# A change to a kernel

A Trainium2 kernel in Tile. Each change is traced through the code before it is run; then its result is given, and at the end why.

## The inputs

From the reference program:

~~~python
D_MODEL = 1024
BATCH = 1
SEQ = 512
DEPTH = 2
DEC_BATCH = 8
DEC_SEQ = 4
PAST_LEN = 1024
PAGE_SIZE = 128
N_A_LAYERS = DEPTH // 2
N_B_LAYERS = DEPTH - N_A_LAYERS
SSM_INNER = 2 * D_MODEL
SSM_HEAD_DIM = 64
SSM_HEADS = SSM_INNER // SSM_HEAD_DIM
SSM_GROUPS = 4
SSM_HEADS_PER_GROUP = SSM_HEADS // SSM_GROUPS
SSM_STATE = 128
CONV_WIDTH = 4
CONV_DIM = SSM_INNER + 2 * SSM_GROUPS * SSM_STATE
SSM_CHUNK = 128
SSM_IN_DIM = SSM_INNER + CONV_DIM + SSM_HEADS
ATT_HEAD_DIM = 128
KV_HEADS = D_MODEL // ATT_HEAD_DIM
WINDOWS = (128, 512, 2048)
DILATIONS = (1, 4, 16)
N_DIL_GROUPS = len(WINDOWS)
Q_HEADS = N_DIL_GROUPS * KV_HEADS
Q_WIDTH = Q_HEADS * ATT_HEAD_DIM
ATT_WIDTH = KV_HEADS * ATT_HEAD_DIM
B_IN_DIM = Q_WIDTH + ATT_WIDTH
WINDOW_MAX = max(WINDOWS)
N_BUCKETS = 32
MAX_DISTANCE = WINDOW_MAX
NORM_EPS = 1e-5
NEG_INF = -1e30
kernel_name = "yoco_ssd_dilated_window_step"
_drawn_inputs = setup_inputs
def setup_inputs(seed: int = 0) -> dict:
    key = jax.random.key(seed)
    ks = jax.random.split(key, 24)
    nrm = jax.random.normal
    f32 = jnp.float32
    n_old = min(WINDOW_MAX, PAST_LEN)
    dt0 = jnp.exp(jax.random.uniform(ks[0], (N_A_LAYERS, SSM_HEADS), f32)
                  * (math.log(0.1) - math.log(0.001)) + math.log(0.001))
    return {
        "x_prompt": nrm(ks[1], (BATCH, SEQ, D_MODEL), f32),
        "x_sample": nrm(ks[2], (DEC_BATCH, DEC_SEQ, D_MODEL), f32),
        "state_ssm": 0.5 * nrm(ks[3], (N_A_LAYERS, DEC_BATCH, SSM_HEADS, SSM_HEAD_DIM, SSM_STATE), f32),
        "state_conv": nrm(ks[4], (N_A_LAYERS, DEC_BATCH, CONV_WIDTH - 1, CONV_DIM), f32),
        "cache_kv": nrm(ks[5], (DEC_BATCH, n_old, 2, KV_HEADS, ATT_HEAD_DIM), f32),
        "a_norm": 1.0 + 0.02 * nrm(ks[6], (N_A_LAYERS, D_MODEL), f32),
        "a_w_in": nrm(ks[7], (N_A_LAYERS, D_MODEL, SSM_IN_DIM), f32) * D_MODEL ** -0.5,
        "a_conv_w": nrm(ks[8], (N_A_LAYERS, CONV_WIDTH, CONV_DIM), f32) * CONV_WIDTH ** -0.5,
        "a_conv_b": 0.02 * nrm(ks[9], (N_A_LAYERS, CONV_DIM), f32),
        "a_dt_bias": dt0 + jnp.log(-jnp.expm1(-dt0)),
        "a_A_log": jnp.log(jax.random.uniform(ks[10], (N_A_LAYERS, SSM_HEADS), f32, 1.0, 16.0)),
        "a_D": 1.0 + 0.02 * nrm(ks[11], (N_A_LAYERS, SSM_HEADS), f32),
        "a_gate_norm": 1.0 + 0.02 * nrm(ks[12], (N_A_LAYERS, SSM_INNER), f32),
        "a_w_out": nrm(ks[13], (N_A_LAYERS, SSM_INNER, D_MODEL), f32) * SSM_INNER ** -0.5,
        "rel_bias": 0.5 * nrm(ks[14], (N_BUCKETS, Q_HEADS), f32),
        "kv_norm": 1.0 + 0.02 * nrm(ks[15], (D_MODEL,), f32),
        "w_kv": nrm(ks[16], (D_MODEL, 2 * ATT_WIDTH), f32) * D_MODEL ** -0.5,
        "b_norm": 1.0 + 0.02 * nrm(ks[17], (N_B_LAYERS, D_MODEL), f32),
        "b_w_in": nrm(ks[18], (N_B_LAYERS, D_MODEL, B_IN_DIM), f32) * D_MODEL ** -0.5,
        "b_w_out": nrm(ks[19], (N_B_LAYERS, ATT_WIDTH, D_MODEL), f32) * ATT_WIDTH ** -0.5,
        "final_norm": 1.0 + 0.02 * nrm(ks[20], (D_MODEL,), f32),
    }
def setup_inputs(seed=0):
    import zlib
    import numpy as np
    out = dict(_drawn_inputs(seed))
    spreads = {}
    factors = {'a_D': 5.432, 'a_gate_norm': 4.046, 'kv_norm': 2.857, 'b_norm': 8.0, 'final_norm': 2.95}
    for name, (base, spread) in spreads.items():
        noise = np.random.default_rng([zlib.crc32(name.encode()), seed]).standard_normal(out[name].shape)
        drawn = base * np.exp(spread * noise) if base else spread * noise
        out[name] = __import__('jax').numpy.asarray(drawn.astype(out[name].dtype))
    for name, factor in factors.items():
        out[name] = (out[name] * factor).astype(out[name].dtype)
    return out
~~~

## The kernel

This version passes the check below. Parts that the changes do not touch are left out, as marked.

~~~python
import math
from contextlib import ExitStack
import numpy as np
import concourse.bacc as bacc
import concourse.bass as bass
import concourse.tile as tile
from concourse import mybir
from concourse._compat import with_exitstack
from concourse.masks import make_identity
F32 = mybir.dt.float32
F32R = mybir.dt.float32r
AF = mybir.ActivationFunctionType
ALU = mybir.AluOpType
AX = mybir.AxisListType
D = 1024
SEQ = 512
NB = 8
TS = 4
T = SEQ + NB * TS
HA = 256
HB = T - HA
KD = D // 128
# ... lines 23 to 27 left out
CONV = 3072
NCT = CONV // 128
ATH = 8
PAST = 1024
NU = 640
SK = NU + TS
V0N = 32 * 63
V1N = 160
VN = V0N + 2 * V1N
# ... lines 37 to 49 stand in the diff
def _bucket(dist):
    n = np.maximum(dist, 0)
    nf = np.maximum(n, 1).astype(np.float32)
    large = 16 + (np.log(nf / np.float32(16.0)) / np.float32(math.log(2048 / 16)) * np.float32(16.0)).astype(np.int32)
    return np.where(n < 16, n, np.minimum(large, 31))
def _one_hot(dist, valid):
    oh = np.zeros((33, dist.size), np.float32)
    d = np.where(valid, dist, 0).reshape(-1)
    v = valid.reshape(-1)
    col = np.arange(d.size)
    oh[_bucket(d)[v], col[v]] = 1.0
# ... lines 61 to 65 left out
def _bias_one_hots():
    r = np.arange(4)[:, None, None, None]
    pb = np.arange(2)[None, :, None, None]
    rk = np.arange(4)[None, None, :, None]
    x = np.arange(63)[None, None, None, :]
    d0 = 4 * (31 - x) + (r - rk) + 128 * (1 - pb)
# ... lines 72 to 79 left out
    for dil, nw in ((1, 128), (4, 128), (16, 128)):
        for t in range(TS):
            dd = PAST + t - pos
            smp.append(_one_hot(dd, (dd >= 0) & (dd % dil == 0) & (dd // dil <= nw)))
    return np.concatenate(parts, 1), np.stack(smp, 1)
def _consts():
# ... lines 86 to 98 left out
    for c, lo in ((0, (row >= 8) & (row < 12)), (2, (row >= 4) & (row < 8)), (4, np.arange(128) >= 33)):
        hl[:, c] = lo
        hl[:, c + 1] = 1 - 2 * lo
# ... lines 102 to 104 left out
def tile_yoco_step(
    ctx: ExitStack,
    tc: tile.TileContext,
    xT, w_in, w_dt, w_out, wkv, wb, wo, gains, convp, dconst, dskip, sconv, s0, ck, cv,
    rel, ohp, ohs, cst, seg,
    yT, kvT, convT, ssmP, ssmS,
):
    nc = tc.nc
    dma = nc.sync.dma_start
# ... lines 114 to 117 left out
    hold = tc.keep_in_program_order
    def mm(*a, **k):
        pin(nc.tensor.matmul(*a, **k))
    def transpose(*a):
        pin(nc.tensor.transpose(*a))
    const = ctx.enter_context(tc.tile_pool(name="const", bufs=1))
    slab = ctx.enter_context(tc.tile_pool(name="slab", bufs=SLAB))
    wpool = ctx.enter_context(tc.tile_pool(name="wpool", bufs=2))
    psum = ctx.enter_context(tc.tile_pool(name="psum", bufs=1, space=bass.MemoryType.PSUM))
    dram = ctx.enter_context(tc.tile_pool(name="dram", bufs=1, space=bass.MemoryType.DRAM))
    def half(name, dt=F32, shape=(128, 4, T)):
        return slab.tile(list(shape), dt, name=name, tag="s")
    def pj(name, cols=512):
        return psum.tile([128, cols], F32, name=name, tag="pj", bufs=3)
    def pss(name, shape=(128, 512)):
        return psum.tile(list(shape), F32, name=name, tag="ss", bufs=5)
    def f32(ap):
# ... lines 135 to 143 stand in the diff
    ones = const.tile([128, 128], F32, name="ones")
    nc.vector.memset(ones, 1.0)
    inv = const.tile([128, 2], F32, name="inv")
    nc.vector.memset(inv[:, 0:1], 1.0 / D)
    nc.vector.memset(inv[:, 1:2], 0.25 / INNER)
    inv_d, inv_i = inv[:, 0:1], inv[:, 1:2]
    epst = const.tile([128, 1], F32, name="epst")
    nc.vector.memset(epst, EPS)
    warm = const.tile([128, 1], F32, name="warm")
    nc.scalar.activation(warm, epst, AF.Sqrt)
    csts = const.tile([128, 166], F32, name="csts")
    nc.gpsimd.dma_start(csts, cst)
    tri, smask, sel, hls = csts[:, 0:128], csts[:, 128:144], csts[:, 144:160], csts[:, 160:166]
    def fetch_w(src):
        raw = wpool.tile([128, 8, 128], F32, name="wraw", bufs=3)
        dma(raw, src)
        return raw
    def split_w(raw, both=None, lo_eng=nc.vector, fixed=False):
        if both is None:
            hi = wpool.tile([128, 8, 128], F32R, name="whi", bufs=2)
            lo = wpool.tile([128, 8, 128], F32R, name="wlo", bufs=2)
        else:
            hi, lo = both[:, 0], both[:, 1]
        a = nc.scalar.activation(hi, raw, AF.Copy)
        b = lo_eng.tensor_tensor(lo, raw, f32(hi), op=ALU.subtract)
        if fixed:
            hold(a)
            hold(b)
        return hi, lo
    def load_w(src, both=None, lo_eng=nc.vector):
        raw = fetch_w(src)
        with tc.high_priority():
            return split_w(raw, both, lo_eng)
    def hi_lo_rows(out, src, c, rows=128):
        nc.scalar.activation(out, src, AF.Copy, scale=hls[0:rows, c + 1:c + 2])
        nc.vector.scalar_tensor_tensor(out, src, hls[0:rows, c:c + 1], f32(out), op0=ALU.mult, op1=ALU.add)
# ... lines 180 to 182 left out
    def proj_steps(p, ws, act_h, act_l, c0, c1, k0=0, k1=None):
        n = len(ws) * 8
        o = p[:, 0:c1 - c0]
        for k in range(k0, n if k1 is None else k1):
            hi, lo = ws[k // 8]
            ah, al = act_h[k // 4][:, k % 4, c0:c1], act_l[k // 4][:, k % 4, c0:c1]
            mm(o, hi[:, k % 8, :], ah, start=k == 0, stop=False)
            yield
            mm(o, hi[:, k % 8, :], al, start=False, stop=False)
            yield
            mm(o, lo[:, k % 8, :], ah, start=False, stop=k == n - 1)
            yield
    def full(*a, **k):
        for _ in proj_steps(*a, **k):
            pass
    BLK = (0, 128, 256, 384, T - 128)
    def ms_add(ms, sq, inv, first, last):
        for b, c0 in enumerate(BLK):
            mm(ms[:, b:b + 1], sq[:, c0:c0 + 128], inv, start=first and b == 0, stop=last, skip_group_check=True)
    def rstd_of(ms):
        sd = const.tile([128, 5], F32, name="sd", bufs=2)
        nc.scalar.activation(sd, ms[:, 0:5], AF.Sqrt, bias=epst)
        nc.vector.reciprocal(sd, sd)
        dgl = half("dg", shape=(128, 4, 136))
# ... lines 207 to 211 left out
        ra, rb = pss("ra"), pss("rb")
        mm(ra.rearrange("p (a b) -> p a b", a=4), ones, dg, start=True, stop=True)
        mm(rb[:, 0:32].rearrange("p (a b) -> p a b", a=4), ones, dl, start=True, stop=True)
        rs = const.tile([128, T], F32, name="rstd", tag="rstd", bufs=2)
        nc.scalar.copy(rs[:, 0:SEQ], ra)
        nc.vector.tensor_copy(rs[:, SEQ:T], rb[:, 0:32])
        return rs
    def rstd_fin(ms, n, b0s, dg, scale=1.0, later=False, keep=lambda ins: ins):
        nb = len(b0s)
        sd = const.tile([128, 5], F32, name="sd", bufs=2)
        keep(nc.scalar.activation(sd[:, 0:nb], ms[:, 0:nb], AF.Sqrt, bias=epst, scale=scale))
        keep(nc.vector.reciprocal(sd[:, 0:nb], sd[:, 0:nb]))
        for b, b0 in enumerate(b0s):
            w = min(128, n - 128 * b)
            keep(nc.vector.tensor_scalar(dg[:, 128 * b:128 * b + w], ident[:, 128 - w:128], sd[:, b:b + 1], None,
                                         op0=ALU.mult))
        def spread():
            rp = pss("rp")
            mm(rp[:, 0:n], ones, dg[:, 0:n], start=True, stop=True)
            return rp
        return spread if later else spread()
    h1d = dram.tile([128, KD, T], F32, name="h1d")
# ... lines 234 to 240 left out
    vnd = dram.tile([NB, TS, ATH, 128], F32, name="vnd")
    def dap(t, off, ap):
        a = t[:]
        return bass.AP(tensor=a.tensor, offset=a.offset + off, ap=ap)
    actx = ExitStack()
    wk = actx.enter_context(tc.tile_pool(name="wk_a", bufs=2))
    ac = actx.enter_context(tc.tile_pool(name="ac", bufs=1))
    def tt(name, cols=T):
        return wk.tile([128, cols], F32, name=name, tag="t", bufs=4)
# ... lines 250 to 258 stand in the diff
    dma(dcs, dconst)
    tm = half("tm").rearrange("p a b -> p (a b)")
    segm = tm[:, 0:136]
    dma(segm, seg)
    cvp = ac.tile([128, NCT, 5], F32, name="cvp")
    dma(cvp, convp)
    scv = ac.tile([128, NCT, NB, 3], F32, name="scv")
    dma(scv, sconv)
    dsk = ac.tile([128, 16], F32, name="dsk")
    dma(dsk, dskip)
    cvo = ac.tile([128, NCT, 27], F32, name="cvo")
    sqx = [half("sqx0"), half("sqx1")]
    def x_square(i, c0, c1):
        hold(nc.scalar.activation(sqx[i][:, :, c0:c1], x_t[i][:, :, c0:c1], AF.Square))
    def x_sum(i, c0, c1):
        sq = sqx[i][:, :, c0:c1]
        hold(nc.vector.tensor_tensor(sq[:, 0:2], sq[:, 0:2], sq[:, 2:4], op=ALU.add))
        hold(nc.vector.tensor_tensor(sq[:, 0], sq[:, 0], sq[:, 1], op=ALU.add))
    def x_means(ms, i, c0, c1, one=False):
        n = c1 - c0
        b0s = [min(128 * b, n - 128) for b in range((n + 127) // 128)]
        for b, b0 in enumerate(b0s):
# ... lines 281 to 341 stand in the diff
    dec = ac.tile([128, 12, NH], F32, name="dec")
    nega = ac.tile([128, 1], F32, name="nega")
    dp = [None]
    def dt_proj():
        dp[0] = pss("dp")
        for k in range(KD):
            for j in range(4):
                xk = x_t[k // 4][:, k % 4, :]
                o = dp[0][32 * j:32 * j + 32]
                mm(o[:, 0:128], wd[:, k, :], xk[:, 128 * j:128 * j + 128], start=k == 0, stop=False, skip_group_check=True)
                mm(o[:, 128:136], wd[:, k, :], xk[:, SEQ + 8 * j:SEQ + 8 * j + 8], start=False, stop=k == KD - 1,
                   skip_group_check=True)
    def dt_chain():
        nc.vector.tensor_scalar(t0, dp[0][:, 0:136], dcs[:, 0:1], None, op0=ALU.add)
        nc.vector.scalar_tensor_tensor(t1, t0, -1.0, t0, op0=ALU.mult, op1=ALU.min)
        nc.scalar.activation(t2, t1, AF.Exp)
        tc.keep_in_program_order(nc.scalar.activation(nega, dcs[:, 1:2], AF.Exp))
        nc.vector.tensor_scalar(t3, t2, 1.0, None, op0=ALU.add)
        nc.scalar.activation(t1, t3, AF.Ln)
        nc.vector.tensor_scalar(t3, t3, -1.0, 1e-30, op0=ALU.add, op1=ALU.max)
        nc.vector.reciprocal(t3, t3)
        nc.vector.tensor_tensor(t1, t1, t2, op=ALU.mult)
        nc.vector.tensor_tensor(t1, t1, t3, op=ALU.mult)
        nc.vector.tensor_scalar(t3, t2, -0.5, 1.0, op0=ALU.mult, op1=ALU.add)
        nc.vector.tensor_tensor(t3, t3, t2, op=ALU.mult)
        nc.vector.tensor_tensor(t1, t1, t3, op=ALU.max)
        nc.vector.scalar_tensor_tensor(t0, t0, 0.0, t1, op0=ALU.max, op1=ALU.add)
        nc.vector.tensor_scalar(t1, t0, nega, -1.0, op0=ALU.mult, op1=ALU.mult)
        nc.vector.tensor_tensor_scan(t2, segm, t1, 0.0, op0=ALU.mult, op1=ALU.add)
        nc.scalar.activation(t3, t2, AF.Exp)
        for c0, n, w in ((0, 1, 128), (128, 2, TS)):
            v = t2[:, c0:c0 + n * w].rearrange("p (n w) -> p n w", w=w)
            o = t4[:, c0:c0 + n * w].rearrange("p (n w) -> p n w", w=w)
            nc.vector.tensor_tensor(o, v[:, :, w - 1:w].to_broadcast([128, n, w]), v, op=ALU.subtract)
        nc.scalar.activation(t4, t4, AF.Exp)
        nc.vector.tensor_tensor(t4, t4, t0, op=ALU.mult)
        dma(acd, t2[:, 0:128])
        dma(ecd, t3[:, 0:128])
        for j in range(4):
            rows = slice(32 * j, 32 * j + 32)
            dma(asd[:, 8 * j:8 * j + 8], t2[rows, 128:136])
            dma(esd[:, 8 * j:8 * j + 8], t3[rows, 128:136])
            dma(dap(eld, (4 + 2 * j) * NH, [[1, NH], [NH, 2]]), t3[rows, 131:136:4])
        dma(dap(eld, 0, [[1, 128], [1, 1]]), t3[:, 127:128])
        dma(dec, dap(eld, 0, [[0, 128], [1, 12 * NH]]))
        nc.gpsimd.memset(pads, 0.0)
        for i, s in enumerate((t2, t0, t4)):
            for r in range(2):
                thrice(pads[:, i, 64 * r:64 * r + 64].rearrange("p (b c) -> p b c", c=32), s[:, 128:136])
    def tok_transposes():
        tp = pss("tp", (128, 4, 128))
        for i, s in enumerate((t2, t0, t4)):
            transpose(tp[:, i, :], s[:, 0:128], ident)
        nc.scalar.copy(tok[:, 0:4].rearrange("p c i h -> p i c h"), tp[:, 0:3].rearrange("p i (c h) -> p i c h", h=NH))
        yield
        tq = pss("tq", (128, 4, 128))
        for i in range(3):
            transpose(tq[:, i, :], pads[:, i, :], ident)
        for r in range(2):
            rows = slice(64 * r, 64 * r + 64)
            tv = tq[rows, 0:3].rearrange("p i (q r h) -> p i q r h", r=2, h=NH)[:, :, :, r, :]
# ... lines 403 to 415 stand in the diff
        o = tt("co", n)
        nc.scalar.activation(o, cb[:, 0:n], AF.Identity, scale=cvp[:, ti, 0:1], bias=cvp[:, ti, 4:5])
        for k in range(1, 4):
            nc.vector.scalar_tensor_tensor(o, cb[:, k:k + n], cvp[:, ti, k:k + 1], o, op0=ALU.mult, op1=ALU.add)
        th = cb[:, 0:n]
        nc.scalar.activation(th, o, AF.Tanh)
        nc.vector.scalar_tensor_tensor(out[:, 0:SEQ], th[:, 0:SEQ], 1.0, o[:, 0:SEQ], op0=ALU.add, op1=ALU.mult)
        nc.vector.scalar_tensor_tensor(out[:, SEQ:T].rearrange("p (b c) -> p b c", c=TS), samp(th), 1.0, samp(o),
                                       op0=ALU.add, op1=ALU.mult)
    def samp(a):
        v = a[:, SEQ + 3:SEQ + 4]
        return bass.AP(tensor=v.tensor, offset=v.offset, ap=[v.ap[0], [7, NB], [1, TS]])
    def bc(ap, n):
        return ap[:, :, None].to_broadcast([ap.shape[0], ap.shape[1], n])
    BT, CT = half("BT"), half("CT")
    v_t = [None] * 4
# ... lines 432 to 438 stand in the diff
            xs_t[ti // 4] = half("xs")
        return xs_t[ti // 4][:, ti % 4, :]
    def conv_tile(ti, w):
# ... lines 442 to 448 stand in the diff
            uz_t[g] = half("uz")
        th = tt("zth")
# ... lines 451 to 459 stand in the diff
    def gate_skip(g):
        v, xs = v_t[g], xs_t[g]
        for i in range(4):
            vi = v[:, i, :]
            nc.vector.scalar_tensor_tensor(vi, xs[:, i, :], dsk[:, 4 * g + i:4 * g + i + 1], vi, op0=ALU.mult, op1=ALU.add)
        v_done.add(g)
        for i in range(z_done.get(g, 0)):
            gate_mul_a(g, i)
    def gate_mul_a(g, i):
        vi, uz = v_t[g][:, i, :], uz_t[g][:, i, :]
        last = g == 3
        (nc.vector if last else nc.gpsimd).tensor_tensor(vi, vi, uz, op=ALU.mult)
# ... lines 472 to 474 left out
        sq = tt("sq")
        nc.scalar.activation(sq, vi, AF.Square)
        if last and i == 3:
            sq_last.append(sq)
        else:
            nc.gpsimd.tensor_tensor(ssq, ssq, sq, op=ALU.add)
    sq_last = []
    grp = {}
    def ssm_chunk(g, c):
        if c == 0:
            v_t[g] = half("v")
# ... lines 486 to 490 left out
        dma(m_t, dap(acd, (32 * c + 8 * g) * 128, [[0, 128], [128, 8], [1, 128]]))
        for h in range(8):
            nc.scalar.activation(m_t[:, h, :], m_t[:, h, :], AF.Relu, scale=-1.0,
                                 bias=tok[:, c, 0, 8 * g + h:8 * g + h + 1])
        nc.scalar.activation(m_t, m_t, AF.Exp, scale=-1.0)
        cbp = pss("cbp")
        transpose(cbp[:, 128:256], BT[:, g, cc], ident)
        mm(cbp[:, 0:128], BT[:, g, cc], CT[:, g, cc], start=True, stop=True)
        xp = pss("xp", (128, 4, 128))
# ... lines 500 to 502 left out
        nc.scalar.copy(bt, cbp[:, 128:256])
# ... lines 504 to 512 left out
        if c:
            ea = wk.tile([128, 4, 128], F32, name="ea", bufs=1)
            for s in range(2):
                dma(ea[64 * s:64 * s + 64], dap(ecd, (32 * c + 8 * g + s) * 128, [[0, 64], [256, 4], [1, 128]]))
        yield
        csp = pss("csp", (128, 8, HP))
        mm(csp.rearrange("p a b -> p (a b)"), bt, xdd.rearrange("p a b -> p (a b)"), start=True, stop=True)
        st = G["st"]
        sn = wk.tile([128, 8, HP], F32, name="st")
        if c:
            nc.gpsimd.tensor_tensor(sn, st, bc(dec[:, c, hs], HP), op=ALU.mult)
            nc.vector.tensor_tensor(sn, csp, sn, op=ALU.add)
            yo = pss("yo", (128, 4, 128))
            for i in range(4):
                mm(yo[:, i, :], st[:, 2 * i:2 * i + 2, :].rearrange("p a b -> p (a b)"), CT[:, g, cc],
                   start=True, stop=True)
            nc.vector.tensor_tensor(ea, yo, ea, op=ALU.mult)
        else:
            nc.scalar.copy(sn, csp)
        G["st"] = sn
        yd = pss("yd", (128, 4, 128))
        for i in range(4):
            for s in range(2):
                mm(yd[64 * s:64 * s + 64, i, :], xdt[:, 2 * i + s, :], m_t[:, 2 * i + s, :], start=True, stop=True)
        if c == 0:
            nc.scalar.copy(v[:, :, cc], yd)
        else:
            nc.vector.tensor_tensor(v[:, :, cc], yd, ea, op=ALU.add)
        if c == 3:
            nc.scalar.dma_start(ssmP[:, 512 * g:512 * g + 512], sn.rearrange("p a b -> p (a b)"))
    def ssm_quad(g, q):
        xs, v, G = xs_t[g], v_t[g], grp[g]
        hs = slice(8 * g, 8 * g + 8)
        if q == 0:
# ... lines 547 to 554 left out
            dma(as_, dap(asd, 8 * g * 32, [[0, 128], [32, 8], [1, 32]]))
            es = wk.tile([128, 4, 32], F32, name="es", bufs=1)
            for s in range(2):
                dma(es[64 * s:64 * s + 64], dap(esd, (8 * g + s) * 32, [[0, 64], [64, 4], [1, 32]]))
# ... lines 559 to 562 left out
        for jp in range(2):
            s_t.append(wk.tile([128, 2, 512], F32, name="s0", bufs=2))
            dma(s_t[jp], s0[g, :, 4 * q + 2 * jp:4 * q + 2 * jp + 2, :])
# ... lines 566 to 570 left out
        cbp = pss("cbp")
        transpose(cbp[:, 128:256], bq, ident)
        mm(cbp[:, 0:16], bq, CT[:, g, SEQ + 16 * q:SEQ + 16 * q + 16], start=True, stop=True)
        xp = pss("xp", (128, 4, 128))
        for i in range(4):
            transpose(xp[:, i, :], xpd[:, i].rearrange("p a b -> p (a b)"), ident)
        yo = pss("yos")
        for j in range(4):
            mm(yo[32 * j:32 * j + 32, :], cp[:, q, j, :], s_t[j // 2][:, j % 2, :], start=True, stop=True)
        bt = wk.tile([128, 128], F32R, name="btr", bufs=1)
        hi_lo_rows(bt, cbp[:, 128:256], 0)
        cbm = wk.tile([128, 16], F32, name="cbs")
        with tc.high_priority():
            nc.vector.tensor_tensor(cbm, cbp[:, 0:16], smask, op=ALU.mult)
        yos = wk.tile([128, 512], F32, name="yos", bufs=1)
        nc.scalar.copy(yos, yo)
        xph = xp.rearrange("p a (h d) -> p (a h) d", d=HP)
        xdt = wk.tile([128, 8, HP], F32, name="xdt", tag="xd", bufs=3)
        with tc.high_priority():
            nc.vector.tensor_tensor(xdt, xph, bc(tok[:, 4 + q, 1, hs], HP), op=ALU.mult)
        xdd = wk.tile([128, 8, HP], F32, name="xdd", tag="xd", bufs=3)
        with tc.high_priority():
# ... lines 593 to 595 left out
        ms = wk.tile([128, 8, 16], F32, name="ms")
        nc.vector.tensor_tensor(ms, as_[:, :, sq_], bc(tok[:, 4 + q, 0, hs], 16), op=ALU.subtract)
        nc.vector.tensor_scalar(ms, ms, 0.0, None, op0=ALU.min)
        nc.scalar.activation(ms, ms, AF.Exp)
        nc.vector.tensor_tensor(ms, ms, cbm[:, None, :].to_broadcast([128, 8, 16]), op=ALU.mult)
# ... lines 601 to 604 left out
        yds = pss("yds", (128, 4, 16))
        for i in range(4):
            for s in range(2):
                mm(yds[64 * s:64 * s + 64, i, :], xdt[:, 2 * i + s, :], ms[:, 2 * i + s, :], start=True, stop=True)
        yot = pss("yot", (128, 4, 4, 32))
# ... lines 610 to 615 left out
        nc.vector.tensor_tensor(v[:, :, SEQ + 16 * q:SEQ + 16 * q + 16], yds,
                                tmp.rearrange("p i j t -> p i (j t)"), op=ALU.add)
        def update(j):
            up = pss("up", (128, 8, HP))
            mm(up.rearrange("p a b -> p (a b)"), bt[32 * j:32 * j + 32, :],
               xr[32 * j:32 * j + 32].rearrange("p a b -> p (a b)"), start=True, stop=True)
            sv = s_t[j // 2][:, j % 2, :].rearrange("p (a b) -> p a b", b=HP)
            nc.vector.tensor_tensor(sv, up, sv, op=ALU.add)
# ... lines 624 to 626 left out
            update(j)
        yield
        update(3)
    def v_split(g, i):
        gg = g_gate[:, 4 * g + i:4 * g + i + 1]
        if i == 0:
            v_h[g], v_l[g] = half("vh", F32R), half("vl", F32R)
        nc.scalar.activation(v_h[g][:, i, :], v_t[g][:, i, :], AF.Copy, scale=gg)
        nc.vector.scalar_tensor_tensor(v_l[g][:, i, :], v_t[g][:, i, :], gg, f32(v_h[g][:, i, :]),
# ... lines 636 to 644 stand in the diff
                nxt = load_w(w_in[i + 1])
            yield from (conv_tile if kind == "x" else z_tile)(t, w)
            if kind == "x" and t == 3:
                yield from tok_transposes()
            if kind == "z" and t in (13, 14):
                for j in range(4):
                    v_split(t - 13, j)
    def run(n):
        for _ in range(n):
            if next(fill, 0) == 0:
# ... lines 655 to 675 stand in the diff
        if u < len(units):
            live.append(units[u][0](*units[u][1]))
            next(live[u])
        run(pace // 2)
        if u:
            next(live[u - 1], 0)
            run(pace - pace // 2)
            next(live[u - 1], 0)
            if u == len(units):
                run(10000)
            if u % 6 == 0:
                gate_skip(u // 6 - 1)
        else:
            run(pace - pace // 2)
    run(10000)
    dma(convT, cvo)
# ... lines 692 to 694 left out
    ms = pss("ms")
    actx.close()
    bctx = ExitStack()
    wk = bctx.enter_context(tc.tile_pool(name="wk_b", bufs=2))
# ... lines 699 to 703 left out
    h_h = [half("hh0", F32R), half("hh1", F32R)]
    h_l = [half("hl0", F32R), half("hl1", F32R)]
    hss = wk.tile([128, T], F32, name="hss", bufs=1)
    sqs = [None]
    def h1_tile(m, pa, pb):
        xk = wk.tile([128, T], F32, name="xk", bufs=2)
        dma(xk, xT[:, m, :])
        hm = h1[m // 4][:, m % 4, :]
        nc.vector.tensor_tensor(blk(hm[:, 0:HA], 2), perm(pa[:, 0:HA], 2), perm(rs_v[:, 0:HA], 2), op=ALU.mult)
        nc.vector.tensor_tensor(blk(hm[:, HA:SEQ], 2), perm(pb[:, 0:SEQ - HA], 2), perm(rs_v[:, HA:SEQ], 2), op=ALU.mult)
        nc.vector.tensor_tensor(hm[:, SEQ:T], pb[:, SEQ - HA:HB], rs_v[:, SEQ:T], op=ALU.mult)
        nc.vector.tensor_tensor(blk(hm[:, 0:SEQ], 4), blk(hm[:, 0:SEQ], 4), perm(xk[:, 0:SEQ], 4), op=ALU.add)
        nc.vector.tensor_tensor(hm[:, SEQ:T], hm[:, SEQ:T], xk[:, SEQ:T], op=ALU.add)
        hh, hl = h_h[m // 4][:, m % 4, :], h_l[m // 4][:, m % 4, :]
        nc.scalar.activation(hh, hm, AF.Copy, scale=g_kv[:, m:m + 1])
        nc.vector.scalar_tensor_tensor(hl, hm, g_kv[:, m:m + 1], f32(hh), op0=ALU.mult, op1=ALU.subtract)
# ... lines 720 to 724 left out
        if m < KD - 1:
            nc.gpsimd.tensor_tensor(hss, hss, sq, op=ALU.add)
        sqs[0] = sq
    def load_out(m):
        return [load_w(w_out[m, :, 0:8, :]), load_w(w_out[m, :, 8:16, :])]
    def bias_tables():
        rl = wk.tile([66, 96], F32, name="rl", tag="tv", bufs=1)
        relt = wk.tile([66, 96], F32R, name="relt", bufs=1)
        for i in range(2):
            dma(rl[33 * i:33 * i + 33, :], rel.rearrange("p a b -> p (a b)"))
# ... lines 735 to 748 left out
        nxt = fetch(0)
        yield
        for q in range(8):
            oh, nxt = nxt, fetch(q + 1)
            if q < 2:
                ov = wk.tile([32, VN // 2], F32, name="ov", tag="tv", bufs=1)
                c = 0
                while c < VN // 2:
# ... lines 757 to 759 left out
                    bp_ = pss("bvp")
                    mm(bp_[0:32, 0:n], relt[:, g, :], oh[:, c:c + n], start=True, stop=True)
# ... lines 762 to 764 left out
                dma(bvd[:, :, q * (VN // 2):(q + 1) * (VN // 2)], ov[0:8, None, :].to_broadcast([8, 32, VN // 2]))
# ... lines 766 to 768 left out
            for i in range(2):
                b0, b1 = pss("bs0"), pss("bs1")
                mm(b0[0:32, 0:512], relt[:, g, :], oh[:, i, 0:512], start=True, stop=True)
                mm(b1[0:32, 0:SK - 512], relt[:, g, :], oh[:, i, 512:SK], start=True, stop=True)
                nc.vector.tensor_copy(bsr[:, i, 0:512], b0[0:32])
                nc.scalar.copy(bsr[:, i, 512:SK], b1[0:32, 0:SK - 512])
                yield
            dma(bsd[:, g, t:t + 2, :], bsr[0:8])
    tables = bias_tables()
    nxt = load_out(0)
    prev = None
    for m in range(KD):
        w = nxt
        pa, pb = pj("pa"), pj("pb")
        if m == 0:
            full(pa, w, v_h, v_l, 0, HA, 0, 12)
            full(pb, w, v_h, v_l, HA, T, 0, 12)
            full(pa, w, v_h, v_l, 0, HA, 12, 15)
            full(pb, w, v_h, v_l, HA, T, 12, 15)
            ms_add(ms, ssq, inv_i, True, False)
            ms_add(ms, sq_last[0], inv_i, False, True)
            full(pa, w, v_h, v_l, 0, HA, 15)
            full(pb, w, v_h, v_l, HA, T, 15)
            nxt = load_out(1)
            prev = pa, pb
            continue
        if m == 1:
            full(pa, w, v_h, v_l, 0, HA, 0, 5)
            rs_v = rstd_of(ms)
            h1_tile(0, *prev)
            full(pa, w, v_h, v_l, 0, HA, 5)
        else:
            full(pa, w, v_h, v_l, 0, HA)
        if m + 1 < KD:
            nxt = load_out(m + 1)
        full(pb, w, v_h, v_l, HA, T)
        h1_tile(m, pa, pb)
        next(tables, 0)
    KT = [half("kt0"), half("kt1")]
    Vb = [half("vb0", shape=(128, 4, 4, 128)), half("vb1", shape=(128, 4, 4, 128))]
    Vr = [half("vr0", shape=(128, 4, 4, 128)), half("vr1", shape=(128, 4, 4, 128))]
    vsn = wk.tile([32, ATH, 128], F32, name="vsn", bufs=1)
    def v_out(h, pa, pb):
        vt = wk.tile([128, T], F32, name="vt", bufs=3)
        nc.vector.tensor_tensor(vt[:, 0:HA], pa[:, 0:HA], rs_h[:, 0:HA], op=ALU.mult)
        nc.vector.tensor_tensor(vt[:, HA:T], pb[:, 0:HB], rs_h[:, HA:T], op=ALU.mult)
        dma(kvT[:, 8 + h, :], vt)
        yield
        vp = pss("vp", (128, 4, 128))
        vsp = pss("vsp")
# ... lines 819 to 821 left out
        nc.scalar.copy(Vb[h // 4][:, :, h % 4, :], vp)
        nc.scalar.copy(vsn[:, h, :], vsp[0:32, 0:128])
# ... lines 824 to 830 left out
    def k_out(h, pa, pb):
        kt = KT[h // 4][:, h % 4, :]
        nc.vector.tensor_tensor(kt[:, 0:HA], pa[:, 0:HA], rs_h[:, 0:HA], op=ALU.mult)
        nc.vector.tensor_tensor(kt[:, HA:T], pb[:, 0:HB], rs_h[:, HA:T], op=ALU.mult)
        dma(kvT[:, h, :], kt)
        yield
    order = [(v_out, h, 8 + h) for h in range(ATH)] + [(k_out, h, h) for h in range(ATH)]
    nxt = load_w(wkv[8])
    prev = iter(())
    for i, (f, h, wi) in enumerate(order):
        w = [nxt]
        pa, pb = pj("pa"), pj("pb")
        if i == 0:
            full(pa, w, h_h, h_l, 0, HA, 0, 7)
            nxt = load_w(wkv[order[1][2]])
            full(pb, w, h_h, h_l, HA, T, 0, 7)
            full(pa, w, h_h, h_l, 0, HA, 7)
            ms = pss("ms")
            ms_add(ms, hss, inv_d, True, False)
            ms_add(ms, sqs[0], inv_d, False, True)
            full(pb, w, h_h, h_l, HA, T, 7)
            prev = pa, pb
            continue
        if i == 1:
            full(pa, w, h_h, h_l, 0, HA, 0, 5)
            rs_h = rstd_of(ms)
            prev = v_out(0, *prev)
            next(prev)
            full(pa, w, h_h, h_l, 0, HA, 5)
        else:
            full(pa, w, h_h, h_l, 0, HA, 0, 5)
            next(prev, 0)
            full(pa, w, h_h, h_l, 0, HA, 5)
        if i + 1 < len(order):
            nxt = load_w(wkv[order[i + 1][2]])
        full(pb, w, h_h, h_l, HA, T, 0, 4)
        next(prev, 0)
        next(tables, 0)
        full(pb, w, h_h, h_l, HA, T, 4)
        if i == 1:
            next(prev, 0)
        prev = f(h, pa, pb)
# ... lines 873 to 877 left out
        if i == 8:
            dma(vnd[:].rearrange("b t h d -> (b t) h d"), vsn)
    b_h, b_l = [half("bh0", F32R)], [half("bl0", F32R)]
    b_h.append(half("bh1", F32R))
    b_l.append(half("bl1", F32R))
    for k in range(KD):
# ... lines 884 to 887 left out
        nc.scalar.activation(hh, tmp, AF.Copy)
        nc.vector.tensor_tensor(hl, tmp, f32(hh), op=ALU.subtract)
    for i in range(2):
        dma(h1d[:, 4 * i:4 * i + 4, :], h1[i])
    bctx.close()
    bctx = ExitStack()
    wk = bctx.enter_context(tc.tile_pool(name="wk_d", bufs=2))
    y_t = [half("y0"), half("y1")]
    o_s = half("os", shape=(128, 2, ATH, 128))
    lse = wk.tile([128, 16], F32, name="lse", bufs=1)
    lsm = wk.tile([128, 16], F32, name="lsm", bufs=1)
    u_s = wk.tile([128, ATH, NB * TS], F32, name="us", bufs=1)
    y_s = wk.tile([128, ATH, NB * TS], F32, name="ys", bufs=1)
    qpad = [wk.tile([128, NB, 32], F32, name=f"qpad{i}", bufs=1) for i in range(2)]
# ... lines 902 to 904 left out
    scale = 1.0 / math.sqrt(128.0)
    qp_t = {}
    y_h, y_l = [None, None], [None, None]
    def q_proj(h, g, w):
# ... lines 909 to 911 left out
        pa, pb = pj("pa"), pj("pb")
        yield from proj_steps(pa, [w], b_h, b_l, 0, HA)
        nc.scalar.activation(qp[:, g, 0:HA], pa[:, 0:HA], AF.Copy, scale=scale)
        yield from proj_steps(pb, [w], b_h, b_l, HA, T)
        nc.scalar.activation(qp[:, g, HA:SEQ], pb[:, 0:SEQ - HA], AF.Copy, scale=scale)
# ... lines 917 to 920 left out
        for c0, c1 in ((HA, T), (0, HA)):
# ... lines 922 to 935 left out
    def gate_mul(h, c0=0, c1=SEQ):
# ... lines 937 to 959 left out
    def attend(h, n):
# ... lines 961 to 969 left out
        k0 = max(0, n - 1) * 128
# ... lines 971 to 1005 left out
        nc.scalar.activation(on, pv, AF.Copy, scale=mx[:, 3:4])
# ... lines 1007 to 1024 left out
    def sample(h, q):
# ... lines 1026 to 1054 left out
        for jp in range(2):
            vc.append(wk.tile([128, 2, 5, 128], F32, name="vc", bufs=2))
            dma(vc[jp], cv[h, q, :, 2 * jp:2 * jp + 2, :, :])
        yield
        w1, w2 = pss("w1", (128, 4, 128)), pss("w2", (128, 2, 128))
# ... lines 1060 to 1128 left out
    def filler():
        nxt = load_w(wb[tiles[0][2]])
        for i, (f, a, _) in enumerate(tiles):
            w = nxt
            if i + 1 < len(tiles):
                nxt = load_w(wb[tiles[i + 1][2]])
            yield from f(*a, w)
        yield from out_proj()
    def out_proj():
# ... lines 1138 to 1147 left out
        def norm_sum(part, c0, c1):
            n = c1 - c0
            b0s = (0, 128, n - 128) if n > 256 else (0, 128)
            ms = pss("ms")
# ... lines 1152 to 1156 left out
        def norm_mul(sums, part, c0, c1):
            ms, n, b0s = sums
            rs = rstd_fin(ms, n, b0s, dgs[part])
# ... lines 1160 to 1165 left out
        for part, (c0, c1) in enumerate(parts):
            n = c1 - c0
            acc = accs[part]
            for m in range(KD):
# ... lines 1170 to 1172 left out
                if part and m == 0:
                    sums = norm_sum(0, *parts[0])
# ... lines 1175 to 1184 left out
    def run(n):
        for _ in range(n):
            if next(fill, 0) == 0:
                return
# ... lines 1189 to 1243 left out
        "w_in": wtiles(wa[:, :5120], KD)[order],
# ... lines 1245 to 1286 left out
def kernel(**inputs):
# ... lines 1288 to 1290 left out
    ins = [nc.dram_tensor(k, arrays[k].shape, mybir.dt.from_np(arrays[k].dtype), kind="ExternalInput").ap() for k in _IN]
# ... lines 1292 to 1296 left out
~~~

## The check

Each version is built for the chip and then run in the instruction-level simulator with its race detector on. The run must end, and the outputs must be finite and agree with the reference within bounds. A version can fail by a data race, a semaphore race, a deadlock, NaN or inf, wrong values, a read of memory that it has not written, or a refusal by the build. The simulator fills memory that was never written with NaN and refuses most reads of bytes that still belong to an earlier tile. Tile gives a tile its slot at its first write; tiles of one tag take their slots in the order in which the code first writes them, while other ready work may be reordered; a deadlock over slots is found when the kernel is built. The race detector takes semaphore waits and drains, with what follows from them, as order. Queue order serves between TensorE's matmuls and transposes, except in the row-tile case below; on another engine it does not order a compute instruction's write after an earlier compute instruction's read, whatever the distance. It also counts as data races, when nothing orders them, two engines on one PSUM bank and 32-partition quadrant, reads included; two matmuls from different row tiles of one tiling mode into one bank and quadrant; and two Pool instructions in which different Q7 cores both read or both write the same 16 partitions, the cores being counted from each operand's start partition. A wait on an engine's compute instruction covers its earlier compute instructions. Most reads of SBUF or PSUM bytes last written under another tensor's name are refused, padding included.

## Change 1, to the kernel above

~~~diff
--- before.py
+++ after.py
@@ -37,13 +37,15 @@
 EPS = 1e-5
 NEG = -1e30
 SLAB = 13
-Z_AT = {1: range(0, 4), 2: range(4, 6), 3: range(6, 16)}
+Z_AT = {1: range(2, 4), 2: range(4, 6), 3: range(6, 16)}
 IN_ORDER = []
 for _g in range(4):
     IN_ORDER += [("x", 16 + _g), ("x", 20 + _g)] + [("x", 4 * _g + _i) for _i in range(4)]
+    if _g == 0:
+        IN_ORDER[3:3] = [("z", 0), ("z", 1)]
     IN_ORDER += [("z", _i) for _i in Z_AT.get(_g, ())]
 OCN = 1
-POOL_A = (0, 1, 2)
+POOL_A = (0, 1, 2, 3)
 POOL_B = (0, 1, 2)
 PRO, OFF, PACE = 7, 14, (72, 62, 64, 44)
 LA, FA, FB = 2, 14, 15
@@ -135,9 +137,8 @@
         return ap.bitcast(F32)
     x_t = [half("x0"), half("x1")]
     gn = const.tile([128, 56], F32, name="gn")
-    for i in range(2):
-        dma(x_t[i][:, :, 0:HA], xT[:, 4 * i:4 * i + 4, 0:HA])
     dma(gn, gains)
+    dma(x_t[0][:, :, 0:HA], xT[:, 0:4, 0:HA])
     g_a, g_gate, g_kv, g_b, g_f = gn[:, 0:8], gn[:, 8:24], gn[:, 24:32], gn[:, 32:40], gn[:, 40:48]
     ident = const.tile([128, 128], F32, name="ident")
     make_identity(nc, ident)
@@ -250,9 +251,11 @@
     x_h = [half("xh0", F32R), half("xh1", F32R)]
     x_l = [half("xl0", F32R), half("xl1", F32R)]
     w_raw = [fetch_w(w_in[0])]
+    dma(x_t[1][:, :, 0:HA], xT[:, 4:8, 0:HA])
+    w_raw.append(fetch_w(w_in[1]))
     for i in range(2):
         dma(x_t[i][:, :, HA:T], xT[:, 4 * i:4 * i + 4, HA:T])
-    w_raw += [fetch_w(w_in[1]), fetch_w(w_in[2])]
+    w_raw.append(fetch_w(w_in[2]))
     wd = wk.tile([128, 8, 32], F32, name="wd", bufs=1)
     dma(wd, w_dt)
     dcs = ac.tile([128, 2], F32, name="dcs")
@@ -281,61 +284,110 @@
             mm(ms[:, b:b + 1], sqx[i][:, 0, c0 + b0:c0 + b0 + 128], inv_d, start=i + b == 0, stop=one or i == 1,
                skip_group_check=True)
         return ms, n, b0s
-    def x_mul(k, c0, c1, rs):
-        xk = x_t[k // 4][:, k % 4, c0:c1]
-        hold(nc.vector.scalar_tensor_tensor(xk, xk, g_a[:, k:k + 1], rs[:, 0:c1 - c0], op0=ALU.mult, op1=ALU.mult))
-        hold(nc.scalar.activation(x_h[k // 4][:, k % 4, c0:c1], xk, AF.Copy))
-    def x_low(k, c0, c1, eng):
-        i, k = k // 4, k % 4
-        hold(eng.tensor_tensor(x_l[i][:, k, c0:c1], x_t[i][:, k, c0:c1], f32(x_h[i][:, k, c0:c1]), op=ALU.subtract))
+    def evac(o, p, rs):
+        if rs is None:
+            nc.scalar.copy(o, p)
+        else:
+            hold(nc.vector.tensor_tensor(o, p, rs, op=ALU.mult))
+    def by_row(t, c0):
+        return t[:, c0:c0 + NB * TS].rearrange("p (b c) -> p b c", c=TS)
+    def conv_in(ti, pa, rs=None):
+        cb = tt("cb", 3 + SEQ + NB * 7)
+        cs = cb[:, 3 + SEQ:].rearrange("p (b c) -> p b c", c=7)
+        nc.gpsimd.memset(cb[:, 0:3], 0.0)
+        nc.gpsimd.tensor_copy(cs[:, :, 0:3], scv[:, ti])
+        evac(cb[:, 3:3 + HA], pa[:, 0:HA], None if rs is None else rs[:, 0:HA])
+        return cb, cs
+    def conv_in2(cbs, pb, rs=None):
+        cb, cs = cbs
+        evac(cb[:, 3 + HA:3 + SEQ], pb[:, 0:SEQ - HA], None if rs is None else rs[:, HA:SEQ])
+        evac(cs[:, :, 3:7], by_row(pb, SEQ - HA), None if rs is None else by_row(rs, SEQ))
+    first = [16, 20, 0]
+    def part(t, k, c0, c1):
+        return t[k // 4][:, k % 4, c0:c1]
+    def raw_high(k0, k1, c0, c1):
+        for k in range(k0, k1):
+            hold(nc.scalar.activation(part(x_h, k, c0, c1), part(x_t, k, c0, c1), AF.Copy, scale=g_a[:, k:k + 1]))
+    def raw_low(k0, k1, c0, c1):
+        for k in range(k0, k1):
+            hold(nc.vector.scalar_tensor_tensor(part(x_l, k, c0, c1), part(x_t, k, c0, c1), g_a[:, k:k + 1],
+                                                f32(part(x_h, k, c0, c1)), op0=ALU.mult, op1=ALU.subtract))
+    def x_mul(k0, k1, c0, c1):
+        for k in range(k0, k1):
+            xk = part(x_t, k, c0, c1)
+            hold(nc.vector.scalar_tensor_tensor(xk, xk, g_a[:, k:k + 1], rs_x[:, c0:c1], op0=ALU.mult, op1=ALU.mult))
+    def x_high(c0, c1):
+        for k in range(KD):
+            hold(nc.scalar.activation(part(x_h, k, c0, c1), part(x_t, k, c0, c1), AF.Copy))
+    def x_low(c0, c1, pool):
+        for k in range(KD):
+            hold((nc.gpsimd if k in pool else nc.vector).tensor_tensor(
+                part(x_l, k, c0, c1), part(x_t, k, c0, c1), f32(part(x_h, k, c0, c1)), op=ALU.subtract))
+    def passes(p, w, c0, c1, one=True, two=True, low_last=False):
+        hi, lo = w
+        o = p[:, 0:c1 - c0]
+        second, third = ((lo, x_h), (hi, x_l)) if low_last else ((hi, x_l), (lo, x_h))
+        for k in range(KD if one else 0):
+            mm(o, hi[:, k, :], part(x_h, k, c0, c1), start=k == 0, stop=False)
+            mm(o, second[0][:, k, :], part(second[1], k, c0, c1), start=False, stop=False)
+        for k in range(KD if two else 0):
+            mm(o, third[0][:, k, :], part(third[1], k, c0, c1), start=False, stop=k == KD - 1)
+    def sums_of(c0, c1):
+        ms = pss("ms")
+        for i in range(2):
+            sums = x_means(ms, i, c0, c1)
+        return sums
+    dga, dgb = tt("dgx"), tt("dgx")
+    rs_x = const.tile([128, T], F32, name="rstd", tag="rstd", bufs=2)
     pinned[0] = True
-    ms = pss("ms")
+    raw_high(0, 4, 0, HA)
+    w_first = [split_w(w_raw[0], None, nc.gpsimd, True)]
+    raw_high(4, 8, 0, HA)
+    raw_low(0, 8, 0, HA)
     for i in range(2):
         x_square(i, 0, HA)
         x_sum(i, 0, HA)
-        sums = x_means(ms, i, 0, HA)
-    w_first = [split_w(w_raw[0], None, nc.gpsimd, True)]
-    rpa = rstd_fin(*sums, tt("dgx"), later=True, keep=hold)
+    w_first.append(split_w(w_raw[1], None, nc.gpsimd, True))
+    pp = [pj("pa"), pj("pb"), pj("pa")]
+    passes(pp[0], w_first[0], 0, HA)
     x_square(0, HA, T)
+    rpa = rstd_fin(*sums_of(0, HA), dga, later=True, keep=hold)
+    raw_high(0, 4, HA, T)
+    raw_low(0, 4, HA, T)
+    w_first.append(split_w(w_raw[2], half("w2", F32R, (128, 2, 8, 128)), nc.gpsimd, True))
+    passes(pp[1], w_first[1], 0, HA)
+    hold(nc.scalar.copy(rs_x[:, 0:HA], rpa()[:, 0:HA]))
+    x_square(1, HA, T)
+    raw_high(4, 8, HA, T)
+    passes(pp[2], w_first[2], 0, HA)
+    cbs = [conv_in(first[i], pp[i], rs_x) for i in range(2)]
     x_sum(0, HA, T)
-    x_square(1, HA, T)
-    rpa = rpa()
-    pp = [pj("pa"), pj("pb"), pj("pa")]
-    def x_part(c0, c1, rs, pool, between=lambda: None):
-        for k in range(KD):
-            x_mul(k, c0, c1, rs)
-        between()
-        for k in range(KD):
-            x_low(k, c0, c1, nc.gpsimd if k in pool else nc.vector)
-    def passes(p, w, c0, c1, hi_only, do_first=True, do_last=True):
-        hi, lo = w
-        o = p[:, 0:c1 - c0]
-        if do_first:
-            for k in range(KD):
-                mm(o, hi[:, k, :], x_h[k // 4][:, k % 4, c0:c1], start=k == 0, stop=False)
-                mm(o, *((hi[:, k, :], x_l[k // 4][:, k % 4, c0:c1]) if hi_only else
-                        (lo[:, k, :], x_h[k // 4][:, k % 4, c0:c1])), start=False, stop=False)
-        if do_last:
-            for k in range(KD):
-                mm(o, *((lo[:, k, :], x_h[k // 4][:, k % 4, c0:c1]) if hi_only else
-                        (hi[:, k, :], x_l[k // 4][:, k % 4, c0:c1])), start=False, stop=k == KD - 1)
-    def w_second():
-        w_first.append(split_w(w_raw[1], None, nc.gpsimd, True))
-        w_first.append(split_w(w_raw[2], half("w2", F32R, (128, 2, 8, 128)), nc.gpsimd, True))
-    x_part(0, HA, rpa, POOL_A)
-    w_second()
+    raw_low(4, 8, HA, T)
     x_sum(1, HA, T)
-    ms = pss("ms")
-    x_means(ms, 0, HA, T)
-    passes(pp[0], w_first[0], 0, HA, False)
-    sums = x_means(ms, 1, HA, T)
-    rpb = rstd_fin(*sums, tt("dgx"), later=True, keep=hold)
-    passes(pp[1], w_first[1], 0, HA, True, True, False)
-    rpb = rpb()
-    passes(pp[1], w_first[1], 0, HA, True, False, True)
-    x_part(HA, T, rpb, POOL_B)
+    x_mul(0, 2, 0, HA)
     hold(nc.gpsimd.tensor_scalar(cvp, cvp, 0.5, None, op0=ALU.mult))
     hold(nc.gpsimd.tensor_scalar(g_gate, g_gate, 0.5, None, op0=ALU.mult))
+    w_more = [split_w(fetch_w(w_in[3]), None, nc.gpsimd, True)]
+    pb0 = pss("pb0")
+    passes(pb0, w_first[0], HA, T, True, False)
+    rpb = rstd_fin(*sums_of(HA, T), dgb, later=True, keep=hold)
+    hold(nc.scalar.activation(warm, epst, AF.Tanh))
+    passes(pb0, w_first[0], HA, T, False, True)
+    hold(nc.scalar.copy(rs_x[:, HA:T], rpb()[:, 0:HB]))
+    x_mul(2, 8, 0, HA)
+    conv_in2(cbs[0], pb0, rs_x)
+    cbs.append(conv_in(first[2], pp[2], rs_x))
+    x_high(0, HA)
+    x_mul(0, 8, HA, T)
+    pb1 = pj("pb")
+    passes(pb1, w_first[1], HA, T)
+    conv_in2(cbs[1], pb1, rs_x)
+    x_low(0, HA, POOL_A)
+    w_more.append(split_w(fetch_w(w_in[4]), None, nc.gpsimd, True))
+    pb2 = pj("pb")
+    passes(pb2, w_first[2], HA, T)
+    x_high(HA, T)
+    x_low(HA, T, POOL_B)
     t0, t1, t2, t3, t4 = (tm[:, 136 * i:136 * i + 136] for i in range(1, 6))
     pads = tm[:, 816:1200].rearrange("p (a b) -> p a b", b=128)
     tok = ac.tile([128, 6, 3, NH], F32, name="tok")
@@ -403,13 +455,11 @@
             nc.scalar.copy(tok[rows, 4:6].rearrange("p q i h -> p i q h"), tv)
         yield
     def conv(ti, pa, pb, out):
-        cb = tt("cb", 3 + SEQ + NB * 7)
-        cs = cb[:, 3 + SEQ:].rearrange("p (b c) -> p b c", c=7)
-        nc.gpsimd.memset(cb[:, 0:3], 0.0)
-        nc.gpsimd.tensor_copy(cs[:, :, 0:3], scv[:, ti])
-        nc.scalar.copy(cb[:, 3:3 + HA], pa)
-        nc.scalar.copy(cb[:, 3 + HA:3 + SEQ], pb[:, 0:SEQ - HA])
-        nc.scalar.copy(cs[:, :, 3:7], pb[:, SEQ - HA:HB].rearrange("p (b c) -> p b c", c=TS))
+        cbs = conv_in(ti, pa)
+        conv_in2(cbs, pb)
+        conv_out(ti, cbs, out)
+    def conv_out(ti, cbs, out):
+        cb, cs = cbs
         nc.gpsimd.tensor_copy(cvo[:, ti, 0:3], cb[:, SEQ:SEQ + 3])
         nc.gpsimd.tensor_copy(cvo[:, ti, 3:27].rearrange("p (b c) -> p b c", c=3), cs[:, :, 4:7])
         n = SEQ + NB * 7
@@ -432,7 +482,7 @@
     xs_t, uz_t = {}, {}
     v_done, z_done = set(), {}
     ssq = ac.tile([128, T], F32, name="ssq")
-    def conv_out(ti):
+    def conv_dst(ti):
         if ti >= 16:
             return (BT if ti < 20 else CT)[:, ti % 4, :]
         if ti % 4 == 0:
@@ -442,7 +492,11 @@
         pa, pb = pj("pa"), pj("pb")
         yield from proj_steps(pa, [w], x_h, x_l, 0, HA)
         yield from proj_steps(pb, [w], x_h, x_l, HA, T)
-        conv(ti, pa[:, 0:HA], pb[:, 0:HB], conv_out(ti))
+        conv(ti, pa[:, 0:HA], pb[:, 0:HB], conv_dst(ti))
+    def z_part(g, i, th, p, c0, c1):
+        p = p[:, 0:c1 - c0]
+        nc.scalar.activation(th[:, c0:c1], p, AF.Tanh, scale=0.5)
+        nc.vector.scalar_tensor_tensor(uz_t[g][:, i, c0:c1], th[:, c0:c1], 1.0, p, op0=ALU.add, op1=ALU.mult)
     def z_tile(zi, w):
         g, i = zi // 4, zi % 4
         if i == 0:
@@ -451,9 +505,7 @@
         for c0, c1 in ((0, HA), (HA, T)):
             p = pj("pa" if c0 == 0 else "pb")
             yield from proj_steps(p, [w], x_h, x_l, c0, c1)
-            p = p[:, 0:c1 - c0]
-            nc.scalar.activation(th[:, c0:c1], p, AF.Tanh, scale=0.5)
-            nc.vector.scalar_tensor_tensor(uz_t[g][:, i, c0:c1], th[:, c0:c1], 1.0, p, op0=ALU.add, op1=ALU.mult)
+            z_part(g, i, th, p, c0, c1)
         z_done[g] = i + 1
         if g in v_done:
             gate_mul_a(g, i)
@@ -636,9 +688,9 @@
                                        op0=ALU.mult, op1=ALU.subtract)
     v_h, v_l = [None] * 4, [None] * 4
     def filler_a():
-        nxt = load_w(w_in[3])
+        nxt = load_w(w_in[5])
         for i, (kind, t) in enumerate(IN_ORDER):
-            if i < 3:
+            if i < 5:
                 continue
             w = nxt
             if i + 1 < len(IN_ORDER):
@@ -655,21 +707,22 @@
                 return
     units = [(f, (g, i)) for g in range(4) for f, i in
              ((ssm_chunk, 0), (ssm_chunk, 1), (ssm_quad, 0), (ssm_chunk, 2), (ssm_chunk, 3), (ssm_quad, 1))]
-    full(pp[2], [w_first[2]], x_h, x_l, 0, HA)
-    first = [16, 20, 0]
-    for i in range(3):
-        pa, pp[i] = pp[i], None
-        if i == 0:
-            pb = pss("pb0")
-        else:
-            pb = pj("pb")
-        passes(pb, w_first[i], HA, T, False)
-        conv(first[i], pa[:, 0:HA], pb[:, 0:HB], conv_out(first[i]))
-        if i == 1:
-            dt_proj()
-            dt_chain()
+    conv_in2(cbs[2], pb2, rs_x)
+    for i in range(2):
+        conv_out(first[i], cbs[i], conv_dst(first[i]))
+    dt_proj()
+    dt_chain()
+    conv_out(first[2], cbs[2], conv_dst(first[2]))
+    uz_t[0] = half("uz")
+    th = [tt("zth"), tt("zth")]
+    for c0, c1 in ((0, HA), (HA, T)):
+        for i in range(2):
+            p = pj("pa")
+            passes(p, w_more[i], c0, c1, low_last=True)
+            z_part(0, i, th[i], p, c0, c1)
+    z_done[0] = 2
     fill = filler_a()
-    run((PRO - 3) * 48 + OFF)
+    run((PRO - 5) * 48 + OFF)
     live = []
     for u in range(len(units) + 1):
         pace = PACE[min(u, len(units) - 1) // 6]
~~~

### Trace

1. The diff in order.
 - Constants: `Z_AT[1]` becomes `range(2, 4)`. `("z", 0), ("z", 1)` go in at `IN_ORDER[3:3]`. `POOL_A` gains 3. `PRO, OFF` stay at 7, 14 as context lines.
 - Loads: `gn` loads first, and the halves of `x_t` are reordered around `w_raw`.
 - Prologue: `evac`, `by_row`, `conv_in`, `conv_in2`, `raw_high`, `raw_low`, new `x_mul`, `x_high`, `x_low` and `passes` are added. So are tiles `dga`, `dgb` (tag "t", 4 slots), `rs_x` (tag "rstd", 2 slots), `pb0` (tag "ss") and `pb1`, `pb2` (tag "pj", 3 slots), plus `w_more`.
 - `conv` is split into `conv_in`, `conv_in2` and `conv_out`. The old `conv_out` becomes `conv_dst`, and `z_part` is factored out.
 - `filler_a` starts at weight 5 and skips `i < 5`.
 - Tail: three conv outputs, `dt_proj`, `dt_chain` and two z tiles are emitted, then `run((PRO - 5) * 48 + OFF)`.

2. The order list. For `_g == 0` the list is x16, x20, x0, x1, x2, x3 before the insertion. After it: x16, x20, x0, z0, z1, x1, x2, x3. Then z2, z3 come with group 1, z4, z5 with group 2, and z6 to z15 with group 3, 16 z tiles in all. `first = [16, 20, 0]` fits entries 0 to 2, and `w_in[3]`, `w_in[4]` fit z0 and z1. The host's `order` is in left-out lines, so its derivation from `IN_ORDER` cannot be checked here.

3. Are the first three products still correct with raw x? `raw_high` writes F32R of x·g, and `raw_low` writes x·g minus that. `passes` adds hi·xh, hi·xl and lo·xh, with `start=k == 0` once and `stop` on the last. rstd depends on the column only, so `evac` multiplying by `rs_x` afterwards gives the same product. For HA to T, n = 288 and the blocks are 0, 128, 160. The last has w = 32 and `ident[:, 96:128]`, which picks tokens 256 to 287. `rs_x[:, HA:T]` takes 288 columns. `by_row(rs, SEQ)` covers 512 to 543 and `by_row(pb, 256)` covers 256 to 287, matching `cs[:, :, 3:7]`. The arithmetic holds.

4. Is raw x or `x_h` overwritten too early? `x_square(1, HA, T)` and both `raw_low` calls for HA to T are emitted before the first `x_mul`. `x_high(0, HA)` follows the three A-half `passes`, and `x_high(HA, T)` follows `pb2`. Tile tracks these write-after-read pairs and places the semaphores, so order closes them.

5. Tag "t", four slots. First writes run dga, cb16, cb20, dgb, cb0. The fifth needs dga, whose last reader is the matmul in `rpa()`; that is emitted before `conv_in` even for cb16, and needs no later slot. The next, `co` for tile 16, needs dgb. dgb is free after `rpb()`, which precedes `conv_in2(cbs[0], ...)`. No cycle appears. The two `zth` tiles come after the conv outputs have finished with theirs.

6. PSUM. Three pj banks hold `pp`. `pb1` waits for `pp[0]`, read out by `conv_in(first[0], ...)`, and `pb2` for `pp[1]`, both evacuated earlier in the text. In "ss", ms, rp, pb0, ms, rp fill five banks, and the first ms and rp are read before the later ones. The z tiles' `pj("pa")` reuse drained banks. `evac` runs on Vector with one PSUM input and one SBUF input, within the limit of one PSUM tensor input that the Trainium skill's PSUM page gives for VectorE. Pool touches only SBUF here.

7. The z bookkeeping. `uz_t[0]` is created at the tail, and `z_part` writes rows 0 and 1. `z_done[0] = 2`. z2 later has `i == 2`, so `z_tile` does not recreate the tile. Consistent.

8. How far does the filler get before the first SSM unit? `run((PRO - 5) * 48 + OFF)` is (7 − 5)·48 + 14 = 110 `next` calls. `proj_steps` yields 3 per k, 24 per half, 48 per tile. Calls 1 to 48 are x1. Call 49 resumes into x1's conv and starts x2. Call 97 does x2's conv and starts x3. Call 110 is the fourteenth matmul of x3's first half. x3's conv would be emitted at call 145. `tok_transposes`, which sits behind `if kind == "x" and t == 3`, also starts at call 145.

9. The old count for comparison: (7 − 3)·48 + 14 = 206, with x1, x2, x3 next in order. Those 144 steps, plus two yields of `tok_transposes`, ended before call 147, and the rest ran into x17. The two z tiles now take two places in `PRO` ahead of x1, so 7 no longer reaches past x3, which is entry 7 (the eighth).

10. Does anything run between call 110 and the first use? At `u = 0` the loop does `live.append(units[u][0](*units[u][1]))`, then `next(live[u])` at once; `run(pace // 2)`, 36 more calls, comes afterwards. So `ssm_chunk(0, 0)` runs to its first yield now. Its printed opening contains `nc.scalar.activation(m_t[:, h, :], ..., bias=tok[:, c, 0, 8 * g + h:...])` for h from 0 to 7. The printed `yield` comes later, ahead of `csp`. Lines 486 to 490 are left out; they sit where the unit's names and `m_t` would be set.

11. Who has written `tok` by then? The printed writes are the two `nc.scalar.copy(tok...)` forms, both in `tok_transposes`. `dt_chain` writes t0 to t4 and `pads`, not `tok`. So the bias reads in all eight activations are traced with no earlier writer. Tile takes dependencies from the access history, so it cannot make them wait for a write traced 35 calls later. The scheduler could at most turn that later write into a write-after-read.

12. The neighbouring operand: `xs_t[0]` row 3 is written by x3's conv, also at call 145 or later. The chunk's xs transposes are in left-out lines 500 to 502, but xs as a whole is a unit input. At that moment row 3 of that slab slot holds nothing of this tile. This is a second read of the same kind.

13. Weighing. Arithmetic, slots and banks close. The shortened run is decisive: on every schedule the first SSM chunk reads `tok` before any write of it. The simulator would meet unwritten NaN or another tile's bytes there. The builder could object to a tile with no slot, which the printed lines do not settle. The forecast is a read of memory never written.

Verdict before the run: it reads memory that it has not written, or goes out of bounds (chance of passing: 5 in 100).

### Result

The version read memory that it had not written, or went out of bounds.

~~~text
RuntimeError: Attempt to read data for sbuf tensor tok_449 (id: 50) accessed memory that's uninitialized
~~~

## Trying a fix

Steps 8 to 11 found this fault: tensor `tok_449` (id 50) in the message is the `tok` tile that `ssm_chunk(0, 0)` reads as bias. The cure is a prologue count of at least 146, which also completes `xs_t[0]`; `PRO = 8` gives 158, with the pace adjusted.

~~~diff
--- before.py
+++ after.py
@@ -48,5 +48,5 @@
 POOL_A = (0, 1, 2, 3)
 POOL_B = (0, 1, 2)
-PRO, OFF, PACE = 7, 14, (72, 62, 64, 44)
+PRO, OFF, PACE = 8, 14, (64, 62, 64, 44)
 LA, FA, FB = 2, 14, 15
 def _bucket(dist):
~~~

Calls 145 and 146 finish x3 and `tok_transposes` before the first unit. Starting 48 calls later would pull later slab tiles forward, so group 0 gives back 6 · 8. Unit 6 then starts at 542, exactly 96 below the former 638, matching the two z tiles removed from the filler. Slab lifetimes therefore keep their places from there. The remaining risk is a fault in the new prologue or left-out code that the early failure hid. Chance of passing: 84 in 100.

The patched version passed the check.

The run confirms that `tok` is written before its first read; it was not run on a chip. The patch cures the fault and keeps the change, giving up 8 filler calls per unit in group 0. The pace was not tested alone, so its need is unproven. "at least 146" is too high for the first unit: call 145 writes `tok[:, 0:4]` and x3; call 146 writes the sample rows, `tok[rows, 4:6]`.

## Why change 1 failed

The rule comes from the code and the message: a tile must be written in traced order before it is read, because Tile has nothing to wait for when no write precedes. Before the change, (7 − 3)·48 + 14 = 206 calls protected these reads.

A chip would be harmed too: the code gives the read no producer, so the bias would be whatever SBUF held (not run).

The trace in hindsight. Steps 8 to 11 decided it.

Step 9 says "the rest ran into x17", which stops short: after call 146, 60 calls remained, of which 48 issue x17's matmuls and 12 go into x21. The conclusion stands.

Step 12 rests on left-out transposes of `xs`. Row 3 is indeed written only from call 145, but the message names `tok` alone. The patched version, with 158 calls, writes both before the first unit.

Step 13 left open whether the builder would object; the result shows that the version was built and failed in the simulator. Step 2 left the host's `order` unchecked. The first result did not settle it; the pass of the patched version shows that the weights arrive in an order that fits the list.

To carry over. When entries are inserted or moved in a list that a generator consumes by a fixed number of steps, or its starting entry or its number of steps changes, recount those steps to the point where the consumer is first emitted, and confirm that the writer of every tile it reads has run by then.
